# A change to a kernel

A Trainium2 kernel in Tile. Each change is traced through the code before it is run; then its result is given, and at the end why.

## The inputs

From the reference program:

~~~python
D_MODEL = 2048
BATCH = 1
SEQ = 512
DEPTH = 1
D_MIX = D_MODEL
D_SGU = D_MIX // 2
D_NA = D_MIX - D_SGU
SGU_CHUNK = 128
SGU_GROUP = 128
SGU_GROUPS = D_SGU // SGU_GROUP
NA_HEAD_DIM = 64
NA_HEADS = D_NA // NA_HEAD_DIM
GRID_W = 64
NA_KH_MAX = 8
NA_KW = 16
NA_QC = 16
NA_KC = NA_QC + NA_KW
IN_SPLITS = (D_SGU, 2 * D_SGU, 3 * D_SGU, 3 * D_SGU + D_NA, 3 * D_SGU + 2 * D_NA, 3 * D_SGU + 3 * D_NA)
D_IN = 3 * D_SGU + 4 * D_NA
DEEPNORM_ALPHA = (2 * DEPTH) ** 0.25
DEEPNORM_BETA = (8 * DEPTH) ** -0.25
ADA_SCALE = 0.1
LN_EPS = 1e-5
kernel_name = "hybrid_sgu_natten_deepnorm_adaln"
_first_inputs = setup_inputs
_narrow_inputs = setup_inputs
_drawn_inputs = setup_inputs
def setup_inputs(seed: int = 0) -> dict:
    key = jax.random.key(seed)
    ks = jax.random.split(key, 14)
    f32 = jnp.float32
    n = lambda k, s: jax.random.normal(k, s, f32)
    return {
        "x": n(ks[0], (BATCH, SEQ, D_MODEL)),
        "c": n(ks[1], (BATCH, D_MODEL)),
        "w_ada": n(ks[2], (DEPTH, D_MODEL, 3 * D_MODEL)) * (D_MODEL ** -0.5) * ADA_SCALE,
        "b_ada": n(ks[3], (DEPTH, 3 * D_MODEL)) * 0.01,
        "w_in": n(ks[4], (DEPTH, D_MODEL, D_IN)) * (D_MODEL ** -0.5),
        "sgu_norm_g": 1.0 + 0.02 * n(ks[5], (DEPTH, D_SGU)),
        "sgu_norm_b": 0.02 * n(ks[6], (DEPTH, D_SGU)),
        "w_spatial": n(ks[7], (DEPTH, SGU_GROUPS, SGU_CHUNK, SGU_CHUNK)) * (SGU_CHUNK ** -0.5),
        "b_spatial": 1.0 + 0.02 * n(ks[8], (DEPTH, SGU_GROUPS, SGU_CHUNK)),
        "rpb": 0.1 * n(ks[9], (DEPTH, NA_HEADS, 2 * NA_KH_MAX - 1, 2 * NA_KW - 1)),
        "w_out": n(ks[10], (DEPTH, D_MIX, D_MODEL)) * (D_MIX ** -0.5) * DEEPNORM_BETA,
        "ln_g": 1.0 + 0.02 * n(ks[11], (DEPTH, D_MODEL)),
        "ln_b": 0.02 * n(ks[12], (DEPTH, D_MODEL)),
    }
def setup_inputs(seed=0):
    import zlib
    import numpy as np
    out = dict(_first_inputs(seed))
    spreads = {}
    factors = {'b_ada': 8.0,
     'sgu_norm_g': 8.0,
     'sgu_norm_b': 8.0,
     'b_spatial': 8.0,
     'rpb': 8.0,
     'ln_g': 2.905,
     'ln_b': 2.906}
    for name, (base, spread) in spreads.items():
        noise = np.random.default_rng([zlib.crc32(name.encode()), seed]).standard_normal(out[name].shape)
        drawn = base * np.exp(spread * noise) if base else spread * noise
        out[name] = __import__('jax').numpy.asarray(drawn.astype(out[name].dtype))
    for name, factor in factors.items():
        out[name] = (out[name] * factor).astype(out[name].dtype)
    return out
def setup_inputs(seed=0):
    out = dict(_narrow_inputs(seed))
    wider = {'sgu_norm_g': 5.23,
     'sgu_norm_b': 5.03,
     'b_spatial': 5.85,
     'rpb': 4.42,
     'ln_g': 3.27,
     'ln_b': 3.27}
    for name, times in wider.items():
        mean = out[name].mean()
        out[name] = (mean + times * (out[name] - mean)).astype(out[name].dtype)
    return out
def setup_inputs(seed=0):
    import zlib
    import numpy as np
    out = dict(_drawn_inputs(seed))
    spreads = {}
    factors = {}
    for name, (base, spread) in spreads.items():
        noise = np.random.default_rng([zlib.crc32(name.encode()), seed]).standard_normal(out[name].shape)
        drawn = base * np.exp(spread * noise) if base else spread * noise
        out[name] = __import__('jax').numpy.asarray(drawn.astype(out[name].dtype))
    for name, factor in factors.items():
        out[name] = (out[name] * factor).astype(out[name].dtype)
    return out
~~~

## The kernel

This version passes the check below. Parts that the changes do not touch are left out, as marked.

~~~python
from contextlib import ExitStack
import concourse.bass as bass
import concourse.tile as tile
from concourse import mybir
from concourse.masks import make_identity
from concourse._compat import with_exitstack
F32 = mybir.dt.float32
F32R = mybir.dt.float32r
AF = mybir.ActivationFunctionType
ALU = mybir.AluOpType
AX = mybir.AxisListType
PSUM = bass.MemoryType.PSUM
P = 128
D = 2048
T = 512
NK = D // P
NT = T // P
ALPHA = 2.0 ** 0.25
EPS = 1e-5
DH = 64
RPB_LEN = 512
COL_U, COL_V, COL_ZA = 0, 1024, 2048
COL_Q, COL_K, COL_VB, COL_ZB = 3072, 4096, 5120, 6144
RAW = 4
RAWG = 2
ADA = 6
SETS = 3
V, U, ZA, VZ0, KQ0 = range(5)
SEGMENTS = [([0], [VZ0, V, U, ZA, KQ0]), ([1], [VZ0, V, U, ZA, KQ0]), ([2], [VZ0, V, U, ZA, KQ0]), ([3], [VZ0, V, U, ZA, KQ0]),
            ([4, 5], [VZ0, V, U, ZA, KQ0]), ([6, 7], [KQ0, V, U, VZ0, ZA])]
BEFORE_LAST = 5 * 6
AHEAD, PER_PAIR = 16, 16
LASTS = [0, 0, 1, 1, 1, 1, 1, 0, 1, 0]
PACE_FIRST = (1.5, 18)
PACES = [(1.2, 2.95), (1.2, 3.15), (1.2, 3.3), (1.2, 3.15)]
PACE_GATE = (1.6, 2)
SPLIT = [1280, 1280, 1280, 1536]
QUERIES = [(0, 192), (64, 320), (192, 448), (320, 512)]
SLOTS = [0, 192, 448, 704, 896]
def run(main, side, pace=1, start=0):
    for i, _ in enumerate(main):
        if i >= start:
            for _ in range(int((i - start + 1) / pace) - int((i - start) / pace)):
                next(side, None)
    for _ in side:
        pass
@with_exitstack
def hybrid_kernel(ctx: ExitStack, tc: tile.TileContext, x, c, w_ada, b_ada_cols, b_gate, w_in,
                  sgu_g, sgu_b, w_sp, b_sp, rpb, band_mask, w_out, ln_g, ln_b, out):
    nc = tc.nc
    pin = tc.keep_in_program_order
    const = ctx.enter_context(tc.tile_pool(name="const", bufs=1))
    wst = ctx.enter_context(tc.tile_pool(name="wst", bufs=3))
    ps_m = ctx.enter_context(tc.tile_pool(name="ps_m", bufs=4, space=PSUM))
    ps_x = ExitStack()
    ps_a = ps_x.enter_context(tc.tile_pool(name="ps_a", bufs=1, space=PSUM))
    rings = {"x": [ps_x.enter_context(tc.tile_pool(name="ps_x", bufs=2, space=PSUM))], "m": [ps_m]}
    turn = [0]
    def bank(ring="x"):
        turn[0] += ring == "m"
        pool = rings[ring][turn[0] % 5 == 0 if len(rings[ring]) > 1 else 0]
        return pool.tile([P, T], F32, name="ps" + ring, tag=ring)
    x_v = x.rearrange("(n p) d -> n p d", p=P)
# ... lines 64 to 67 left out
    c_sb = const.tile([P, NK], F32, name="c_sb")
    nc.sync.dma_start(out=c_sb, in_=c)
    bada = const.tile([P, 2, NK], F32, name="bada")
    nc.scalar.dma_start(out=bada, in_=b_ada_cols.rearrange("p (s k) -> p s k", s=2))
    nc.vector.tensor_scalar(out=bada[:, 1, :], in0=bada[:, 1, :], scalar1=1.0, scalar2=None, op0=ALU.add)
    one = const.tile([P, 1], F32, name="one")
    nc.vector.memset(one, 1.0)
    mask = const.tile([P, 160], F32, name="mask")
    nc.scalar.dma_start(out=mask, in_=band_mask)
    nc.scalar.activation(out=c_sb, in_=c_sb, func=AF.Silu)
    ident = const.tile([P, P], F32, name="ident")
    make_identity(nc, ident)
    mhalf = const.tile([P, 16], F32, name="mhalf")
    nc.vector.memset(mhalf, -0.5)
    h_hi = const.tile([P, NK, T], F32R, name="h_hi")
    h_lo = const.tile([P, NK, T], F32R, name="h_lo")
    gate1 = const.tile([P, D], F32, name="gate1")
    def tok(t):
        return slice(t * P, (t + 1) * P)
    def rsqrt_var(var, n, rstd):
        t = wst.tile([P, n], F32, name="vareps", tag="vareps", bufs=2)
        nc.vector.tensor_scalar(out=t, in0=var, scalar1=EPS, scalar2=None, op0=ALU.add)
        nc.gpsimd.tensor_tensor(out=rstd, in0=t, in1=mhalf[:, :n], op=ALU.pow)
    plan = []
    loaded = []
    ready = []
    at = [0, 0]
# ... lines 95 to 97 left out
    def plan_group(src, pieces, ks, lo):
        for k0 in ks:
            plan.append((src, k0, pieces, lo))
    def gate_part(step):
        return step // 2, slice((step % 2) * 1024, (step % 2 + 1) * 1024)
    def pump():
        while True:
            gate = at[0] < len(plan) and isinstance(plan[at[0]], int)
            room = (RAWG if gate else RAW) - sum(g == gate for g, _ in loaded)
            w_room = at[0] < len(plan) and room > 0
            a_room = bool(ada_before) and len(ada_tiles) < ADA
            if a_room and (ada_before[0] <= at[0] or not w_room):
                ada_load[0](ada_tiles)
                ada_before.pop(0)
            elif w_room and (not ada_before or ada_before[0] > at[0]):
                load_w()
            else:
                return
    def load_w():
        what = plan[at[0]]
        at[0] += 1
        if isinstance(what, int):
            j, cs = gate_part(what)
            raw = hold[0].tile([P, 1024], F32, name="rawg", tag="rawg", bufs=RAWG)
            nc.sync.dma_start(out=raw, in_=w_ada_v[:, j, 2 * D + cs.start:2 * D + cs.stop])
        else:
            src, k0, pieces, _ = what
            raw = wst.tile([P, 1024], F32, name="raw", tag="raw", bufs=RAW)
            o = 0
            for c0, w in pieces:
                nc.sync.dma_start(out=raw[:, o:o + 2 * w].rearrange("p (k w) -> p k w", k=2), in_=src[:, k0:k0 + 2, c0:c0 + w])
                o += 2 * w
        loaded.append((isinstance(what, int), raw))
    def split_w():
        pump()
        if not loaded:
            load_w()
        what = plan[at[1]]
        at[1] += 1
        raw = loaded.pop(0)[1]
        if isinstance(what, int):
            j, cs = gate_part(what)
            nc.vector.scalar_tensor_tensor(out=gate1[:, cs], in0=raw, scalar=c_sb[:, j:j + 1], in1=gate1[:, cs],
                                           op0=ALU.mult, op1=ALU.add)
            return
        _, k0, pieces, lo = what
        shape = [P, 1024]
        if len(plan) - 6 < at[1] <= len(plan) - 2:
            hi = hold[0].tile(shape, F32R, name="khi", tag="khi", bufs=4)
            low = hold[0].tile(shape, F32R, name="klo", tag="klo", bufs=4)
        else:
            if at[1] <= BEFORE_LAST and at[1] % (SETS + 1) == 0:
                hi, low = [hold[0].tile(shape, F32R, name=n, tag="extra", bufs=2) for n in ("xhi", "xlo")]
            else:
                hi = wst.tile(shape, F32R, name="whi", tag="whi", bufs=SETS)
                low = wst.tile(shape, F32R, name="wlo", tag="wlo", bufs=SETS)
        nc.scalar.copy(out=hi, in_=raw)
        eng = nc.gpsimd if lo == "pool" else nc.vector
        eng.tensor_tensor(out=low, in0=raw, in1=hi.bitcast(F32), op=ALU.subtract)
        ready.append((hi, low, k0, [w for _, w in pieces]))
    def next_ws(n):
        while at[1] < len(plan) and len(ready) < depth[0] + (at[1] < BEFORE_LAST):
            split_w()
        return [ready.pop(0) for _ in range(n)]
    def next_w():
        return next_ws(1)[0]
    def mm3(ps, wl, i, kl, chan_major, first, last, part=slice(0, T), of=lambda i: slice(i, T, 4)):
        hi, lo, k0, widths = wl
        kk = k0 + kl
        col, o = i * P if chan_major else part.start, 0
        for w in widths:
            if col < w:
                break
            col, o = col - w, o + 2 * w
        cs = slice(o + kl * w + col, o + kl * w + (col + P if chan_major else part.stop))
        if chan_major:
            trip = ((hi[:, cs], h_hi[:, kk, :]), (hi[:, cs], h_lo[:, kk, :]), (lo[:, cs], h_hi[:, kk, :]))
        else:
            t_hi, t_lo = h_hi[:, kk, of(i)], h_lo[:, kk, of(i)]
            trip = ((t_hi, hi[:, cs]), (t_hi, lo[:, cs]), (t_lo, hi[:, cs]))
        for j, (a, b) in enumerate(trip):
            nc.tensor.matmul(ps, lhsT=a, rhs=b, start=first and j == 0, stop=last and j == 2)
    def mm_vz(ps, wl, i, kl, first, last):
        if i >= 2:
            mm3(ps, wl, i, kl, True, first, last)
            return
        hi, lo, k0, (w, _) = wl
        cs = slice(kl * w, (kl + 1) * w)
        for t in range(2):
            a_hi, a_lo = [h[:, k0 + kl, tok(2 * i + t)] for h in (h_hi, h_lo)]
            for j, (a, b) in enumerate(((a_hi, hi), (a_hi, lo), (a_lo, hi))):
                nc.tensor.matmul(ps[:, t * w:(t + 1) * w], lhsT=a, rhs=b[:, cs], start=first and t == 0 and j == 0,
                                 stop=last and t == 1 and j == 2)
    def project(kind, evac):
        pss = [bank("m") for _ in range(4)]
        for ch in range(8):
            wl = next_w()
            for i in range(4):
                for kl in range(2):
                    ends = ch + kl == 0, ch == 7 and kl == 1
                    if kind == "vz":
                        mm_vz(pss[i], wl, i, kl, *ends)
                    else:
                        mm3(pss[i], wl, i, kl, kind == "c", *ends)
                if ch == 7:
                    evac(i, pss[i])
                yield
    KQS = [[(COL_K + q * 256, 256), (COL_Q + q * 256, 256)] for q in range(4)]
    VZS = [[(COL_VB + q * 256, 256), (COL_ZB + q * 256, 256)] for q in range(4)]
    EVEN = list(range(0, NK, 2))
    firsts = {V: [(COL_V, 512)], U: [(COL_U, 512)], ZA: [(COL_ZA, 512)], VZ0: VZS[0], KQ0: KQS[0]}
    for pairs, order in SEGMENTS:
        for q in order:
            plan_group(w_in_v, firsts[q], [2 * pair for pair in pairs], "pool")
    for q in range(1, 4):
        for pieces in (VZS[q], KQS[q]):
            for k in EVEN:
                plan_group(w_in_v, pieces, [k], "pool" if k == 12 else "dve")
    first_gate = len(plan) - 48
    for step in range(32):
        plan.insert(first_gate + (step // 2) * 5 + 3 * (step % 2), step)
    for col in (COL_V, COL_U, COL_ZA):
        plan_group(w_in_v, [(col + 512, 512)], EVEN, "dve")
    for cg in range(4):
        plan_group(w_out_v, [(cg * 512, 512)], [8, 10, 12, 14, 0, 2, 4, 6], "dve")
    ya = ctx.enter_context(tc.tile_pool(name="ya", bufs=1))
    y_a0 = ya.tile([P, 4, T], F32, name="y_a0")
    y_a0 = [y_a0[:, i, :] for i in range(4)]
    res = []
    def vz_products(wl, last, evac=None):
        for i in range(4):
            for kl in range(2):
                mm_vz(res[i], wl, i, kl, False, last and kl == 1)
            if last:
                evac(i, res[i])
            yield
    mid = ExitStack()
    spool = mid.enter_context(tc.tile_pool(name="spool", bufs=1))
    def room(i, dtype=F32):
        return spool.tile([P, 1024], dtype, name="s", tag=f"s{i}")
    def four(*rooms):
        return [t[:, i * T:(i + 1) * T] for t in map(room, rooms) for i in range(2)]
    acc_v = four(0, 1)
    acc_z = four(2, 3)
    yb = mid.enter_context(tc.tile_pool(name="yb", bufs=1))
    y_b = [[t[:, i, :] for i in range(4)] for t in [yb.tile([P, 4, T], F32, name=f"y_b{i}") for i in range(2)]]
    accs = {V: (acc_v, False), U: (y_a0, True), ZA: (acc_z, True), KQ0: (y_b[1], True)}
    with tc.tile_pool(name="ph1", bufs=1) as ph1:
        hold[0] = ph1
        ada_groups = [(0, 1), (1, 1)] + [(k, 2) for k in EVEN[1:]]
        ada_plan = [(k0, nk, j0, 4 // nk) for k0, nk in ada_groups for j0 in range(0, NK, 4 // nk)]
        ada_at = [0]
        def load_ada(tiles):
            k0, nk, j0, step = ada_plan[ada_at[0]]
            ada_at[0] += 1
            w = nk * P
            wt = ph1.tile([P, step, 2, w], F32, name="wada", tag="ada", bufs=ADA)
            for s in range(2):
                nc.sync.dma_start(out=wt[:, :, s, :],
                                  in_=w_ada_v[:, j0:j0 + step, s * D + k0 * P:s * D + k0 * P + w])
            tiles.append(wt)
        ada_load[0] = load_ada
        for k0, nk in ada_groups:
            ada_before += [2 if k0 == 1 else 5 * k0 // 2] * (4 * nk)
        def ada_next():
            if not ada_tiles:
                pump()
            return ada_tiles.pop(0)
        modc = ph1.tile([P, 2, NK], F32, name="modc")
        xt = ph1.tile([P, NT, D], F32, name="xt")
        scratch = [gate1[:, i * T:(i + 1) * T] for i in range(4)]
        acc_ps = [ps_a.tile([P, T], F32, name=f"ada{i}") for i in range(2)]
        def ada_dve(k0, nk):
            w = nk * P
            step = 4 // nk
            part = [t[:, :2 * w].rearrange("p (s w) -> p s w", s=2) for t in acc_ps]
            for j0 in range(0, NK, step):
                wt = ada_next()
                for j in range(j0, j0 + step):
                    cj = c_sb[:, j:j + 1]
                    acc = part[j % 2]
                    if j < 2:
                        nc.vector.tensor_scalar(out=acc, in0=wt[:, j - j0], scalar1=cj, scalar2=None, op0=ALU.mult)
                    else:
                        nc.vector.scalar_tensor_tensor(out=acc, in0=wt[:, j - j0], scalar=cj, in1=acc, op0=ALU.mult, op1=ALU.add)
                pump()
                yield
            even, both = [scratch[i][:, :2 * w].rearrange("p (s w) -> p s w", s=2) for i in range(2)]
            nc.scalar.copy(out=even, in_=part[0])
            nc.vector.tensor_tensor(out=both, in0=part[1], in1=even, op=ALU.add)
            pc = acc_ps[0][:, T - 2:] if nk == 1 else bank()[:, :2 * nk]
            pc = pc.rearrange("p (s k) -> p s k", s=2)
            for s in range(2):
                for i in range(nk):
                    nc.tensor.matmul(pc[:, s, i:i + 1], lhsT=both[:, s, i * P:(i + 1) * P], rhs=one, start=True, stop=True)
            nc.vector.tensor_tensor(out=modc[:, :, k0:k0 + nk], in0=pc, in1=bada[:, :, k0:k0 + nk], op=ALU.add)
            yield
        def make_h(kk, direct=False):
            xn = xt[:, :, kk * P:(kk + 1) * P]
            h_hi_k, h_lo_k = [h[:, kk, :].rearrange("p (n k) -> p n k", n=NT) for h in (h_hi, h_lo)]
            sc, bi = modc[:, 1, kk:kk + 1], modc[:, 0, kk:kk + 1]
            if direct:
                nc.scalar.activation(out=h_hi_k, in_=xn, func=AF.Identity, scale=sc, bias=bi)
                pin(nc.vector.tensor_scalar(out=xn, in0=xn, scalar1=sc, scalar2=bi, op0=ALU.mult, op1=ALU.add))
            else:
                nc.scalar.activation(out=xn, in_=xn, func=AF.Identity, scale=sc, bias=bi)
                nc.scalar.copy(out=h_hi_k, in_=xn)
            nc.vector.tensor_tensor(out=h_lo_k, in0=xn, in1=h_hi_k.bitcast(F32), op=ALU.subtract)
        def prepare():
            for k0, nk in ada_groups:
                yield from ada_dve(k0, nk)
                for kk in range(k0, k0 + nk):
                    make_h(kk, k0 < 2)
                    yield
        prep = prepare()
        def advance(n):
            for _ in range(n):
                next(prep, None)
        mv = ph1.tile([P, NT, 2], F32, name="mv")
        rstd = ph1.tile([P, NT], F32, name="rstd")
        for n in range(NT):
            for i in range(0, D, 1024):
                nc.sync.dma_start(out=xt[:, n, i:i + 1024], in_=x_v[n][:, i:i + 1024])
        def first_norm(n):
            xn = xt[:, n, :]
            st = ph1.tile([P, 4, 6], F32, name="st", tag="st", bufs=2)
            for i in range(4):
                nc.vector.bn_stats(out=st[:, i, :], in_=xn[:, i * 512:(i + 1) * 512])
            nc.vector.bn_aggr(out=mv[:, n, :], in_=st)
            nc.gpsimd.tensor_scalar(out=mv[:, n, 0:1], in0=mv[:, n, 0:1], scalar1=-1.0, scalar2=0.0, op0=ALU.mult, op1=ALU.add)
            nc.gpsimd.tensor_scalar(out=rstd[:, n:n + 1], in0=mv[:, n, 1:2], scalar1=1.0, scalar2=EPS, op0=ALU.mult, op1=ALU.add)
            nc.gpsimd.tensor_tensor(out=rstd[:, n:n + 1], in0=rstd[:, n:n + 1], in1=mhalf[:, 0:1], op=ALU.pow)
            for q in range(4):
                cs = slice(q * T, (q + 1) * T)
                nc.gpsimd.tensor_scalar(out=xn[:, cs], in0=xn[:, cs], scalar1=mv[:, n, 0:1], scalar2=rstd[:, n:n + 1],
                                        op0=ALU.add, op1=ALU.mult)
                pt = bank("m").rearrange("p (i k) -> p i k", i=4)
                for i in range(4):
                    nc.tensor.transpose(pt[:, i, :], xn[:, q * T + i * P:q * T + (i + 1) * P], ident)
                nc.scalar.copy(out=xn[:, cs].rearrange("p (i k) -> p i k", i=4), in_=pt)
                yield
        for n in range(NT - 1):
            for _ in first_norm(n):
                pass
        lasts = first_norm(NT - 1)
        for what in LASTS:
            next(prep if what else lasts, None)
        res += [bank("m") for _ in range(4)]
        turn[0] = 4
        def sum_evac(q, i, ps, first):
            acc = accs[q][0][i]
            if first:
                nc.scalar.copy(out=acc, in_=ps)
            elif q in (ZA, KQ0):
                part = scratch[2 + i % 2]
                nc.scalar.copy(out=part, in_=ps)
                nc.gpsimd.tensor_tensor(out=acc, in0=part, in1=acc, op=ALU.add)
            else:
                nc.vector.tensor_tensor(out=acc, in0=ps, in1=acc, op=ALU.add)
        def sums(q, wls, i, first):
            ps = bank()
            for n, wl in enumerate(wls):
                for kl in range(2):
                    mm3(ps, wl, i, kl, accs[q][1], n + kl == 0, n == len(wls) - 1 and kl == 1)
                if n < len(wls) - 1:
                    yield
            sum_evac(q, i, ps, first)
            yield
        def first_segment():
            wz, wv = next_ws(2)
            for i in range(4):
                mm_vz(res[i], wz, i, 0, True, False)
            two = [bank() for _ in range(2)]
            for i in range(2):
                mm3(two[i], wv, i, 0, False, True, False)
            advance(6)
            for i in range(4):
                mm_vz(res[i], wz, i, 1, False, False)
            yield
            for i in range(2):
                mm3(two[i], wv, i, 1, False, False, True)
                sum_evac(V, i, two[i], True)
                yield
            for i in range(2, 4):
                yield from sums(V, [wv], i, True)
            for q in SEGMENTS[0][1][2:]:
                wls = next_ws(1)
                for i in range(4):
                    yield from sums(q, wls, i, True)
        def segment(s):
            pairs, order = SEGMENTS[s]
            for q in order:
                if q == VZ0:
                    for _ in pairs:
                        yield from vz_products(next_w(), False)
                else:
                    wls = next_ws(len(pairs))
                    for i in range(4):
                        yield from sums(q, wls, i, False)
        steps, taken, total = 0, 0, 11 * (len(EVEN) - 1)
        for s in range(len(SEGMENTS) - 1):
            for _ in (segment(s) if s else first_segment()):
                steps += 1
                at_least = steps * 11 / AHEAD if steps <= AHEAD else 11 + (steps - AHEAD) * 11 / PER_PAIR
                while taken < min(total, int(at_least)):
                    advance(1)
                    taken += 1
        advance(total)
    ps_x.close()
    ps_x = ExitStack()
    rings["x"][0] = ps_x.enter_context(tc.tile_pool(name="ps_x1", bufs=4, space=PSUM))
    nc.gpsimd.memset(gate1, 0.0)
    nc.scalar.dma_start(out=gate1[0:1, :], in_=b_gate)
    def sgu(half, v, y, gB, bB, wsT, bs, sv):
        hs = slice(half * 512, (half + 1) * 512)
        wsT, bs, sv = [t.rearrange("p (g q) -> p g q", g=4) for t in (wsT, bs, sv)]
        nc.scalar.dma_start(out=gB, in_=sgu_g[:, hs].to_broadcast([P, 512]))
        nc.scalar.dma_start(out=bB, in_=sgu_b[:, hs].to_broadcast([P, 512]))
        nc.scalar.dma_start(out=wsT, in_=w_sp[:, half * 4:(half + 1) * 4, :])
        nc.scalar.dma_start(out=bs, in_=b_sp[:, hs].rearrange("o (g p) -> o g p", g=4).to_broadcast([P, 4, P]))
        for n in range(4):
            mvs = wst.tile([P, 4, 2], F32, name="mvs", tag="mvs", bufs=2)
            rs = wst.tile([P, 4], F32, name="rss", tag="rss", bufs=2)
            st = wst.tile([P, 4, 6], F32, name="sts", tag="sts", bufs=2)
            for g in range(4):
                nc.vector.bn_stats(out=st[:, g, :], in_=v[n][:, tok(g)])
                nc.vector.bn_aggr(out=mvs[:, g, :], in_=st[:, g, :])
            rsqrt_var(mvs[:, :, 1], 4, rs)
            yield
            for g in range(4):
                nc.vector.tensor_scalar(out=v[n][:, tok(g)], in0=v[n][:, tok(g)], scalar1=mvs[:, g, 0:1],
                                        scalar2=rs[:, g:g + 1], op0=ALU.subtract, op1=ALU.mult)
            nc.gpsimd.tensor_tensor(out=v[n], in0=v[n], in1=gB, op=ALU.mult)
            nc.gpsimd.tensor_tensor(out=v[n], in0=v[n], in1=bB, op=ALU.add)
            yield
        yield
        for g in range(4):
            ps = bank()
            for n in range(4):
                nc.tensor.matmul(ps[:, tok(n)], lhsT=v[n][:, tok(g)], rhs=wsT[:, g, :], start=True, stop=True)
            nc.vector.tensor_tensor(out=sv, in0=ps.rearrange("p (n q) -> p n q", n=4),
                                    in1=bs[:, g:g + 1, :].to_broadcast([P, 4, P]), op=ALU.add)
            yg = y[g].rearrange("p (q n) -> p n q", n=4)
            nc.vector.tensor_tensor(out=yg, in0=sv, in1=yg, op=ALU.mult)
            yield
    att_ctx = ExitStack()
    att = att_ctx.enter_context(tc.tile_pool(name="att", bufs=2))
    hold[0] = att
    def evac_kq(kq):
        k2, klo, q2 = kq
        half = [slice(0, 64), slice(64, 128)]
        def f(i, ps):
            pr = i % 2
            for hd in range(2):
                own, other = half[hd], half[1 - hd]
                if i < 2:
                    t = k2[:, 2 * pr + hd, :]
                    nc.scalar.copy(out=t[own], in_=ps[own])
                    nc.scalar.copy(out=t[other], in_=ps[own])
                    nc.vector.tensor_tensor(out=klo[own, 2 * pr + hd, :], in0=ps[own], in1=t[own].bitcast(F32), op=ALU.subtract)
                else:
                    t = q2[:, 2 * pr + hd, :]
                    nc.scalar.copy(out=t[own], in_=ps[own])
                    nc.vector.tensor_tensor(out=t[other], in0=ps[own], in1=t[own].bitcast(F32), op=ALU.subtract)
        return f
    def y_slot(qi, pr):
        return y_b[qi // 2][(qi % 2) * 2 + pr]
    def evac_vz(qi, vb):
        def f(i, ps):
            if i >= 2:
                nc.scalar.activation(out=y_slot(qi, i - 2), in_=ps, func=AF.Silu)
            else:
                nc.scalar.copy(out=vb[:, 2 * i:2 * i + 2, :], in_=ps.rearrange("p (t c) -> p t c", t=2))
        return f
    v_hi = att.tile([P, 4, 4, P], F32R, name="v_hi", bufs=1)
    v_lo = att.tile([P, 4, 4, 64], F32R, name="v_lo", bufs=1)
    nc.vector.memset(v_hi[:, :, :, 64:].bitcast(F32), 1.0)
    klo = att.tile([P, 4, T], F32R, name="klo", bufs=1)
    for hd in range(2):
        nc.gpsimd.memset(klo[64 - 64 * hd:128 - 64 * hd, hd::2, :].bitcast(F32), 0.0)
    def attention(qi, kq, vb):
        k2, klo, q2 = kq
        def scores(pr, hd, s, top):
            h = 2 * pr + hd
            tt = att.tile([P, 256], F32, name="tt", tag="tt")
            nc.scalar.dma_start(out=tt, in_=rpb[qi * 4 + h])
            bm = att.tile([P, 640], F32, name="bm", tag="bm", bufs=2)
# ... lines 485 to 504 left out
        def ends(a):
            n = a.shape[-1] // 64
            return a.rearrange("p (i k) -> p i k", k=64)[:, 0:n:n - 1]
        def maxima(top, out):
            nc.vector.transpose(out, top)
            r = att.tile([P, 32], F32, name="r", tag="rr", bufs=1)
            nc.vector.tensor_reduce(out=r, in_=out.rearrange("p (b k) -> p b k", k=32), axis=AX.X, op=ALU.max)
            yield
            g = att.tile([32, 4, 32], F32, name="g", tag="g", bufs=1)
            for q in range(4):
                nc.vector.tensor_copy(out=g[:, q], in_=r[32 * q:32 * q + 32])
            m = att.tile([P, 32], F32, name="m", tag="m", bufs=1)
# ... lines 517 to 524 left out
        def shift(s, m):
            twice = s[:, 64:832].rearrange("p (i b k) -> p i b k", i=3, b=2)
            mid = m[:, 64:448].rearrange("p (i o k) -> p i o k", i=3, o=1).to_broadcast([P, 3, 2, P])
            nc.gpsimd.tensor_tensor(out=twice, in0=twice, in1=mid, op=ALU.subtract)
            nc.gpsimd.tensor_tensor(out=ends(s), in0=ends(s), in1=ends(m), op=ALU.subtract)
        def values(pr, hd, hi, lo, sums):
            h = 2 * pr + hd
            ps = bank()
            for t in range(4):
                q, sl = slice(*QUERIES[t]), slice(SLOTS[t], SLOTS[t + 1])
                nc.tensor.matmul(ps[:, q], lhsT=v_hi[:, t, h, :], rhs=hi[:, sl], start=t == 0, stop=False, skip_group_check=True)
                nc.tensor.matmul(ps[0:64, q], lhsT=v_lo[:, t, h, :], rhs=hi[:, sl], start=False, stop=False, skip_group_check=True)
                nc.tensor.matmul(ps[:, q], lhsT=v_hi[:, t, h, :], rhs=lo[:, sl], start=False, stop=t == 3, skip_group_check=True)
            nc.vector.transpose(sums, ps[64:128])
            return ps
        vv = vb.rearrange("p t (h c) -> p t h c", h=4)
        nc.scalar.copy(out=v_hi[:, :, :, 0:64], in_=vv)
        nc.vector.tensor_tensor(out=v_lo, in0=vv, in1=v_hi[:, :, :, 0:64].bitcast(F32), op=ALU.subtract)
        for pr in range(2):
            last = qi == 3 and pr == 1
            sc = [room(0), att.tile([P, 1024], F32, name="s", tag="vb", bufs=1) if last else room(1)]
            sc = [t[:, :SLOTS[4]] for t in sc]
            x = att.tile([P, 2, 2 * T], F32, name="x", tag="hi", bufs=1)
# ... lines 548 to 554 left out
            hi = att.tile([P, 2, 2 * T], F32R, name="hi", tag="hi", bufs=1)
# ... lines 556 to 566 left out
            w = att.tile([P, T], F32, name="w", tag="w", bufs=1)
# ... lines 568 to 571 left out
            rec = att.tile([P, 16, 1], F32, name="rec", tag="r", bufs=1)
            nc.vector.reciprocal(out=rec, in_=w.rearrange("p (b k) -> p b k", k=32)[:, :, 0:1])
            wide = att.tile([P, T], F32, name="wide", tag="hi", bufs=1)
# ... lines 575 to 580 left out
            yield
            nc.gpsimd.tensor_tensor(out=y_slot(qi, pr), in0=w, in1=y_slot(qi, pr), op=ALU.mult)
            yield
    def kq_tile():
        return (att.tile([P, 4, T], F32R, name="k2", tag="k2", bufs=1), klo,
                att.tile([P, 4, T], F32R, name="q2", tag="q2", bufs=1))
    def vb_tile():
        return att.tile([P, 4, 256], F32, name="vb", tag="vb", bufs=1)
    vb, kq = vb_tile(), kq_tile()
    def last_segment():
        pairs, order = SEGMENTS[-1]
        for q in order:
            pss = None if q == VZ0 else [bank() for _ in range(4)]
            for n, pair in enumerate(pairs):
                wl, last = next_w(), n == len(pairs) - 1
                if q == VZ0:
                    yield from vz_products(wl, last, evac_vz(0, vb))
                    continue
                for i in range(4):
                    for kl in range(2):
                        mm3(pss[i], wl, i, kl, accs[q][1], n + kl == 0, last and kl == 1)
                    if last:
                        acc = accs[q][0][i]
                        nc.vector.tensor_tensor(out=acc, in0=pss[i], in1=acc, op=ALU.add)
                        if q == KQ0:
                            evac_kq(kq)(i, acc)
                        elif q == ZA:
                            nc.scalar.activation(out=acc, in_=acc, func=AF.Silu)
                            nc.vector.tensor_tensor(out=y_a0[i], in0=y_a0[i], in1=acc, op=ALU.mult)
                        else:
                            nc.scalar.activation(out=acc, in_=acc, func=AF.Gelu)
                    yield
    run(last_segment(), sgu(0, acc_v, y_a0, *y_b[1], y_b[0][3]), *PACE_FIRST)
    ps_x.close()
    rings["x"][0] = ctx.enter_context(tc.tile_pool(name="ps_x2", bufs=3, space=PSUM))
    rings["m"].append(ctx.enter_context(tc.tile_pool(name="ps_m5", bufs=1, space=PSUM)))
    for qi in range(1, 4):
        side = attention(qi - 1, kq, vb)
        vb = vb_tile()
        def both():
            yield from project("vz", evac_vz(qi, vb))
            yield from project("c", evac_kq(next_kq))
        next_kq = kq = kq_tile()
        run(both(), side, *PACES[qi - 1])
    def gate_sum(pool):
        ones = pool.tile([P, P], F32R, name="ones")
        nc.vector.memset(ones.bitcast(F32), 1.0)
        for i in range(4):
            part = gate1[:, i * T:(i + 1) * T]
            hi, lo = [pool.tile([P, T], F32R, name=f"g{n}", tag=f"g{n}", bufs=2) for n in ("hi", "lo")]
            nc.scalar.copy(out=hi, in_=part)
            nc.vector.tensor_tensor(out=lo, in0=part, in1=hi.bitcast(F32), op=ALU.subtract)
            yield
            pg = bank()
            nc.tensor.matmul(pg, lhsT=ones, rhs=hi, start=True, stop=False)
            nc.tensor.matmul(pg, lhsT=ones, rhs=lo, start=False, stop=True)
            nc.vector.tensor_scalar(out=part, in0=pg, scalar1=1.0, scalar2=None, op0=ALU.add)
            yield
    last_att = attention(3, kq, vb)
    v1, y_a1 = [], []
    def gelu_to(tiles, rooms):
        def f(i, ps):
            if i % 2 == 0:
                tiles.extend(four(rooms[i // 2]))
            nc.scalar.activation(out=tiles[i], in_=ps, func=AF.Gelu)
        return f
    def last_two():
        yield from project("t", gelu_to(v1, (1, 3)))
        yield from project("c", gelu_to(y_a1, (0, 2)))
    run(last_two(), last_att, *PACES[3])
    att_ctx.close()
    with tc.tile_pool(name="sg1", bufs=1) as sg:
        gtiles = [sg.tile([P, 512], F32, name=f"sgp{i}") for i in range(5)]
        def gate_and_sgu():
            yield from sgu(1, v1, y_a1, *gtiles)
            yield from gate_sum(sg)
        def evac_za(i, ps):
            zt = sg.tile([P, T], F32, name="zt", tag="zt", bufs=2)
            nc.scalar.activation(out=zt, in_=ps, func=AF.Silu)
            nc.vector.tensor_tensor(out=y_a1[i], in0=y_a1[i], in1=zt, op=ALU.mult)
# ... lines 661 to 666 left out
    with tc.tile_pool(name="ph3", bufs=1) as ph3:
        xr = ph3.tile([P, NT, D], F32, name="xr")
        for n in range(NT):
            nc.scalar.dma_start(out=xr[:, n, :], in_=x_v[n])
        gl = ph3.tile([P, D], F32, name="gl")
        bl = ph3.tile([P, D], F32, name="bl")
        nc.scalar.dma_start(out=gl, in_=ln_g.to_broadcast([P, D]))
        nc.scalar.dma_start(out=bl, in_=ln_b.to_broadcast([P, D]))
        st = ph3.tile([P, NT, 5, 6], F32, name="st3")
        mv = ph3.tile([P, NT, 2], F32, name="mv3")
        rs = ph3.tile([P, NT], F32, name="rs3")
        hold[0] = ph3
        def evac_o(t, c0, ps, n):
            cs = slice(c0, c0 + ps.shape[-1])
            tmp = ph3.tile([P, T], F32, name="tmpo", tag="tmpo", bufs=2)[:, :ps.shape[-1]]
            nc.vector.tensor_tensor(out=tmp, in0=ps, in1=gate1[:, cs], op=ALU.mult)
            nc.vector.scalar_tensor_tensor(out=xr[:, t, cs], in0=xr[:, t, cs], scalar=ALPHA, in1=tmp, op0=ALU.mult, op1=ALU.add)
            nc.vector.bn_stats(out=st[:, t, n, :], in_=xr[:, t, cs])
        def finish(t):
            nc.vector.bn_aggr(out=mv[:, t, :], in_=st[:, t, :5 if t == NT - 1 else 4])
            rsqrt_var(mv[:, t, 1:2], 1, rs[:, t:t + 1])
            nb = ph3.tile([P, 1], F32, name="nb", tag="nb", bufs=2)
# ... lines 689 to 702 left out
        def out_w(ch):
            wl = next_w()
            return wl[:2] + (2 * ch,) + wl[3:]
        WHOLE, HALVES = [slice(0, T)], [slice(0, T // 2), slice(T // 2, T)]
# ... lines 707 to 710 left out
            def products(t, i, wl, ch):
                for kl in range(2):
                    mm3(pss[t][i], wl, t, kl, False, ch + kl == 0, ch == 7 and kl == 1, parts[t][i], tok)
            def evac(t, i):
                evac_o(t, cg * T + parts[t][i].start, pss[t][i], cg + i)
# ... lines 716 to 734 left out
_INS = ["x", "c", "w_ada", "b_ada_cols", "b_gate", "w_in", "sgu_g", "sgu_b", "w_sp", "b_sp", "rpb", "band_mask", "w_out", "ln_g", "ln_b"]
def _band_mask(np):
    m = np.full((8, 16, 80), -1e30, np.float32)
    for c in range(16):
        for o, first, n, edge in ((0, 0, 24, range(8)), (24, -8, 32, ()), (56, -8, 24, range(8, 16))):
            for i in range(n):
                q = first + i
                if q in edge or -8 <= c - q <= 7:
                    m[:, c, o + i] = 0.0
    return np.broadcast_to(_keys(m).reshape(128, 10, 1, 8), (128, 10, 2, 8)).reshape(128, 160)
def _keys(a):
    rest = a.shape[2:]
    return a.reshape(4, 2, 2, 8, -1).transpose(2, 1, 3, 0, 4).reshape(128, *rest)
# ... lines 748 to 775 left out
def kernel(**inputs):
# ... lines 777 to 782 left out
    for name in _INS:
        a = _np.ascontiguousarray(laid[name])
        arrays[f"in_{name}_dram"] = a
        args.append(nc.dram_tensor(f"in_{name}_dram", a.shape, mybir.dt.from_np(a.dtype), kind="ExternalInput").ap())
    args.append(nc.dram_tensor("out_0_dram", (512, 2048), F32, kind="ExternalOutput").ap())
# ... lines 788 to 793 left out
~~~

## The check

Each version is built for the chip and then run in the instruction-level simulator with its race detector on. The run must end, and the outputs must be finite and agree with the reference within bounds. A version can fail by a data race, a semaphore race, a deadlock, NaN or inf, wrong values, a read of memory that it has not written, or a refusal by the build. The simulator fills memory that was never written with NaN and refuses most reads of bytes that still belong to an earlier tile. Tile gives a tile its slot at its first write; tiles of one tag take their slots in the order in which the code first writes them, while other ready work may be reordered; a deadlock over slots is found when the kernel is built.

## Change 1, to the kernel above

~~~diff
--- before.py
+++ after.py
@@ -29,9 +29,10 @@
 SEGMENTS = [([0], [VZ0, V, U, ZA, KQ0]), ([1], [VZ0, V, U, ZA, KQ0]), ([2], [VZ0, V, U, ZA, KQ0]), ([3], [VZ0, V, U, ZA, KQ0]),
             ([4, 5], [VZ0, V, U, ZA, KQ0]), ([6, 7], [KQ0, V, U, VZ0, ZA])]
 BEFORE_LAST = 5 * 6
+FIRST_GATE = 56
 AHEAD, PER_PAIR = 16, 16
-LASTS = [0, 0, 1, 1, 1, 1, 1, 0, 1, 0]
-PACE_FIRST = (1.5, 18)
+LASTS = [1, 1, 0, 0, 0, 0, 1, 1, 1, 1]
+PACE_FIRST = (1.5, 19)
 PACES = [(1.2, 2.95), (1.2, 3.15), (1.2, 3.3), (1.2, 3.15)]
 PACE_GATE = (1.6, 2)
 SPLIT = [1280, 1280, 1280, 1536]
@@ -103,7 +104,7 @@
     def pump():
         while True:
             gate = at[0] < len(plan) and isinstance(plan[at[0]], int)
-            room = (RAWG if gate else RAW) - sum(g == gate for g, _ in loaded)
+            room = (RAWG if gate else RAW - 1) - sum(g == gate for g, _ in loaded)
             w_room = at[0] < len(plan) and room > 0
             a_room = bool(ada_before) and len(ada_tiles) < ADA
             if a_room and (ada_before[0] <= at[0] or not w_room):
@@ -137,8 +138,8 @@
         raw = loaded.pop(0)[1]
         if isinstance(what, int):
             j, cs = gate_part(what)
-            nc.vector.scalar_tensor_tensor(out=gate1[:, cs], in0=raw, scalar=c_sb[:, j:j + 1], in1=gate1[:, cs],
-                                           op0=ALU.mult, op1=ALU.add)
+            pin(nc.vector.scalar_tensor_tensor(out=gate1[:, cs], in0=raw, scalar=c_sb[:, j:j + 1], in1=gate1[:, cs],
+                                               op0=ALU.mult, op1=ALU.add))
             return
         _, k0, pieces, lo = what
         shape = [P, 1024]
@@ -213,11 +214,10 @@
         for pieces in (VZS[q], KQS[q]):
             for k in EVEN:
                 plan_group(w_in_v, pieces, [k], "pool" if k == 12 else "dve")
-    first_gate = len(plan) - 48
-    for step in range(32):
-        plan.insert(first_gate + (step // 2) * 5 + 3 * (step % 2), step)
     for col in (COL_V, COL_U, COL_ZA):
         plan_group(w_in_v, [(col + 512, 512)], EVEN, "dve")
+    for step in range(32):
+        plan.insert(FIRST_GATE + (step // 2) * 5 + 3 * (step % 2), step)
     for cg in range(4):
         plan_group(w_out_v, [(cg * 512, 512)], [8, 10, 12, 14, 0, 2, 4, 6], "dve")
     ya = ctx.enter_context(tc.tile_pool(name="ya", bufs=1))
@@ -267,31 +267,45 @@
         xt = ph1.tile([P, NT, D], F32, name="xt")
         scratch = [gate1[:, i * T:(i + 1) * T] for i in range(4)]
         acc_ps = [ps_a.tile([P, T], F32, name=f"ada{i}") for i in range(2)]
-        def ada_dve(k0, nk):
-            w = nk * P
-            step = 4 // nk
-            part = [t[:, :2 * w].rearrange("p (s w) -> p s w", s=2) for t in acc_ps]
-            for j0 in range(0, NK, step):
+        def ada_tensor(kk):
+            pc = [t[:, T - 2 + kk:T - 1 + kk] for t in acc_ps]
+            for j0 in range(0, NK, 4):
                 wt = ada_next()
-                for j in range(j0, j0 + step):
-                    cj = c_sb[:, j:j + 1]
-                    acc = part[j % 2]
+                for j in range(j0, j0 + 4):
+                    for s in range(2):
+                        nc.tensor.matmul(pc[s], lhsT=wt[:, j - j0, s, :], rhs=c_sb[:, j:j + 1], start=j == 0, stop=j == NK - 1)
+                pump()
+                yield
+            for s in range(2):
+                nc.vector.tensor_tensor(out=modc[:, s, kk:kk + 1], in0=pc[s], in1=bada[:, s, kk:kk + 1], op=ALU.add)
+            yield
+        def ada_vector(k0, before):
+            even, both = scratch[:2]
+            for j0 in range(0, NK, 2):
+                wt = ada_next()
+                for j in range(j0, j0 + 2):
+                    cj, acc = c_sb[:, j:j + 1], acc_ps[j % 2]
                     if j < 2:
                         nc.vector.tensor_scalar(out=acc, in0=wt[:, j - j0], scalar1=cj, scalar2=None, op0=ALU.mult)
                     else:
-                        nc.vector.scalar_tensor_tensor(out=acc, in0=wt[:, j - j0], scalar=cj, in1=acc, op0=ALU.mult, op1=ALU.add)
+                        nc.vector.scalar_tensor_tensor(out=even if j == NK - 2 else acc, in0=wt[:, j - j0], scalar=cj, in1=acc,
+                                                       op0=ALU.mult, op1=ALU.add)
                 pump()
                 yield
-            even, both = [scratch[i][:, :2 * w].rearrange("p (s w) -> p s w", s=2) for i in range(2)]
-            nc.scalar.copy(out=even, in_=part[0])
-            nc.vector.tensor_tensor(out=both, in0=part[1], in1=even, op=ALU.add)
-            pc = acc_ps[0][:, T - 2:] if nk == 1 else bank()[:, :2 * nk]
-            pc = pc.rearrange("p (s k) -> p s k", s=2)
+                if j0 == 2 * (k0 > 4):
+                    yield from before
+            nc.vector.tensor_tensor(out=both, in0=acc_ps[1], in1=even, op=ALU.add)
+            yield
+        def ada_end(k0):
+            pc = bank()[:, :4].rearrange("p (s k) -> p s k", s=2)
             for s in range(2):
-                for i in range(nk):
-                    nc.tensor.matmul(pc[:, s, i:i + 1], lhsT=both[:, s, i * P:(i + 1) * P], rhs=one, start=True, stop=True)
-            nc.vector.tensor_tensor(out=modc[:, :, k0:k0 + nk], in0=pc, in1=bada[:, :, k0:k0 + nk], op=ALU.add)
-            yield
+                for i in range(2):
+                    nc.tensor.matmul(pc[:, s, i:i + 1], lhsT=scratch[1][:, (2 * s + i) * P:(2 * s + i + 1) * P], rhs=one, start=True, stop=True)
+            nc.vector.tensor_tensor(out=modc[:, :, k0:k0 + 2], in0=pc, in1=bada[:, :, k0:k0 + 2], op=ALU.add)
+            yield
+            for kk in range(k0, k0 + 2):
+                make_h(kk)
+                yield
         def make_h(kk, direct=False):
             xn = xt[:, :, kk * P:(kk + 1) * P]
             h_hi_k, h_lo_k = [h[:, kk, :].rearrange("p (n k) -> p n k", n=NT) for h in (h_hi, h_lo)]
@@ -304,17 +318,22 @@
                 nc.scalar.copy(out=h_hi_k, in_=xn)
             nc.vector.tensor_tensor(out=h_lo_k, in0=xn, in1=h_hi_k.bitcast(F32), op=ALU.subtract)
         def prepare():
-            for k0, nk in ada_groups:
-                yield from ada_dve(k0, nk)
-                for kk in range(k0, k0 + nk):
-                    make_h(kk, k0 < 2)
-                    yield
+            for kk in range(2):
+                yield from ada_tensor(kk)
+                make_h(kk, True)
+                yield
+            before = iter(())
+            for k0 in EVEN[1:]:
+                yield from ada_vector(k0, before)
+                before = ada_end(k0)
+            yield from before
         prep = prepare()
         def advance(n):
             for _ in range(n):
                 next(prep, None)
         mv = ph1.tile([P, NT, 2], F32, name="mv")
         rstd = ph1.tile([P, NT], F32, name="rstd")
+        nb = ph1.tile([P, NT], F32, name="nb")
         for n in range(NT):
             for i in range(0, D, 1024):
                 nc.sync.dma_start(out=xt[:, n, i:i + 1024], in_=x_v[n][:, i:i + 1024])
@@ -327,10 +346,15 @@
             nc.gpsimd.tensor_scalar(out=mv[:, n, 0:1], in0=mv[:, n, 0:1], scalar1=-1.0, scalar2=0.0, op0=ALU.mult, op1=ALU.add)
             nc.gpsimd.tensor_scalar(out=rstd[:, n:n + 1], in0=mv[:, n, 1:2], scalar1=1.0, scalar2=EPS, op0=ALU.mult, op1=ALU.add)
             nc.gpsimd.tensor_tensor(out=rstd[:, n:n + 1], in0=rstd[:, n:n + 1], in1=mhalf[:, 0:1], op=ALU.pow)
+            nc.gpsimd.tensor_scalar(out=nb[:, n:n + 1], in0=mv[:, n, 0:1], scalar1=rstd[:, n:n + 1], scalar2=0.0, op0=ALU.mult, op1=ALU.add)
             for q in range(4):
                 cs = slice(q * T, (q + 1) * T)
-                nc.gpsimd.tensor_scalar(out=xn[:, cs], in0=xn[:, cs], scalar1=mv[:, n, 0:1], scalar2=rstd[:, n:n + 1],
-                                        op0=ALU.add, op1=ALU.mult)
+                if q == 1:
+                    nc.scalar.activation(out=xn[:, cs], in_=xn[:, cs], func=AF.Identity, scale=rstd[:, n:n + 1], bias=nb[:, n:n + 1])
+                else:
+                    eng = nc.vector if q == 2 or q == 3 == n else nc.gpsimd
+                    eng.tensor_scalar(out=xn[:, cs], in0=xn[:, cs], scalar1=mv[:, n, 0:1], scalar2=rstd[:, n:n + 1],
+                                      op0=ALU.add, op1=ALU.mult)
                 pt = bank("m").rearrange("p (i k) -> p i k", i=4)
                 for i in range(4):
                     nc.tensor.transpose(pt[:, i, :], xn[:, q * T + i * P:q * T + (i + 1) * P], ident)
@@ -344,24 +368,24 @@
             next(prep if what else lasts, None)
         res += [bank("m") for _ in range(4)]
         turn[0] = 4
-        def sum_evac(q, i, ps, first):
+        def sum_evac(q, i, ps, seg):
             acc = accs[q][0][i]
-            if first:
+            if seg == 0:
                 nc.scalar.copy(out=acc, in_=ps)
-            elif q in (ZA, KQ0):
+            elif q == ZA and seg < 4:
                 part = scratch[2 + i % 2]
                 nc.scalar.copy(out=part, in_=ps)
                 nc.gpsimd.tensor_tensor(out=acc, in0=part, in1=acc, op=ALU.add)
             else:
                 nc.vector.tensor_tensor(out=acc, in0=ps, in1=acc, op=ALU.add)
-        def sums(q, wls, i, first):
+        def sums(q, wls, i, seg):
             ps = bank()
             for n, wl in enumerate(wls):
                 for kl in range(2):
                     mm3(ps, wl, i, kl, accs[q][1], n + kl == 0, n == len(wls) - 1 and kl == 1)
                 if n < len(wls) - 1:
                     yield
-            sum_evac(q, i, ps, first)
+            sum_evac(q, i, ps, seg)
             yield
         def first_segment():
             wz, wv = next_ws(2)
@@ -376,14 +400,14 @@
             yield
             for i in range(2):
                 mm3(two[i], wv, i, 1, False, False, True)
-                sum_evac(V, i, two[i], True)
+                sum_evac(V, i, two[i], 0)
                 yield
             for i in range(2, 4):
-                yield from sums(V, [wv], i, True)
+                yield from sums(V, [wv], i, 0)
             for q in SEGMENTS[0][1][2:]:
                 wls = next_ws(1)
                 for i in range(4):
-                    yield from sums(q, wls, i, True)
+                    yield from sums(q, wls, i, 0)
         def segment(s):
             pairs, order = SEGMENTS[s]
             for q in order:
@@ -393,12 +417,12 @@
                 else:
                     wls = next_ws(len(pairs))
                     for i in range(4):
-                        yield from sums(q, wls, i, False)
-        steps, taken, total = 0, 0, 11 * (len(EVEN) - 1)
+                        yield from sums(q, wls, i, s)
+        steps, taken, total = 0, 0, 12 * (len(EVEN) - 1)
         for s in range(len(SEGMENTS) - 1):
             for _ in (segment(s) if s else first_segment()):
                 steps += 1
-                at_least = steps * 11 / AHEAD if steps <= AHEAD else 11 + (steps - AHEAD) * 11 / PER_PAIR
+                at_least = steps * 14 / AHEAD if steps <= AHEAD else 14 + (steps - AHEAD) * 12 / PER_PAIR
                 while taken < min(total, int(at_least)):
                     advance(1)
                     taken += 1
@@ -408,7 +432,7 @@
     rings["x"][0] = ps_x.enter_context(tc.tile_pool(name="ps_x1", bufs=4, space=PSUM))
     nc.gpsimd.memset(gate1, 0.0)
     nc.scalar.dma_start(out=gate1[0:1, :], in_=b_gate)
-    def sgu(half, v, y, gB, bB, wsT, bs, sv):
+    def sgu(half, v, y, gB, bB, wsT, bs, sv, ring="x"):
         hs = slice(half * 512, (half + 1) * 512)
         wsT, bs, sv = [t.rearrange("p (g q) -> p g q", g=4) for t in (wsT, bs, sv)]
         nc.scalar.dma_start(out=gB, in_=sgu_g[:, hs].to_broadcast([P, 512]))
@@ -432,7 +456,7 @@
             yield
         yield
         for g in range(4):
-            ps = bank()
+            ps = bank(ring)
             for n in range(4):
                 nc.tensor.matmul(ps[:, tok(n)], lhsT=v[n][:, tok(g)], rhs=wsT[:, g, :], start=True, stop=True)
             nc.vector.tensor_tensor(out=sv, in0=ps.rearrange("p (n q) -> p n q", n=4),
@@ -610,7 +634,7 @@
                         else:
                             nc.scalar.activation(out=acc, in_=acc, func=AF.Gelu)
                     yield
-    run(last_segment(), sgu(0, acc_v, y_a0, *y_b[1], y_b[0][3]), *PACE_FIRST)
+    run(last_segment(), sgu(0, acc_v, y_a0, *y_b[1], y_b[0][3], "m"), *PACE_FIRST)
     ps_x.close()
     rings["x"][0] = ctx.enter_context(tc.tile_pool(name="ps_x2", bufs=3, space=PSUM))
     rings["m"].append(ctx.enter_context(tc.tile_pool(name="ps_m5", bufs=1, space=PSUM)))
~~~

### Trace

1. The hunks in order.
 - Constants: `FIRST_GATE = 56`, a new `LASTS`, and `PACE_FIRST` starting at 19.
 - `pump`: three unsplit `raw` tiles where four were allowed; the tag keeps `bufs=RAW`, which is 4.
 - `split_w`: `pin` around the gate's `scalar_tensor_tensor`.
 - `plan`: the first of the 32 gate entries moves from index 40 to 56, and the loop that inserts them now stands after the one for the V, U and ZA halves.
 - `ada_dve` becomes `ada_tensor`, `ada_vector` and `ada_end`; they touch `acc_ps`, `scratch[0:2]`, `modc` and an "x" bank.
 - `prepare`: the end of one pair runs inside the next pair.
 - `first_norm`: a new tile `nb`, and quarters spread over three engines.
 - `sum_evac`/`sums`: `seg` replaces `first`; KQ0 goes to the Vector engine, and ZA does too from segment 4.
 - Pacing: `total` is 84, with rates 14/16 and 12/16.
 - `sgu`: gains `ring`; its first call takes "m".

2. `LASTS` is `[1,1,0,0,0,0,1,1,1,1]`. Four zeros run `first_norm(3)` through q=3, whose copy precedes the yield. Six ones run `ada_tensor(0)`: four tile steps, one `modc` step, then `make_h(0, True)`. The zeros come before the last four ones, so `make_h(0)` reads finished transposes. In `first_segment`, `advance(6)` covers `ada_tensor(1)` and `make_h(1)` before the `kl=1` products. Both are in place.

3. `ada_tensor`: for kk=0 the outputs are column 510 of `ada0` (s=0) and of `ada1` (s=1); for kk=1, column 511. Can the two open groups clear each other? The Trainium skill's PSUM page says a first matmul clears the bits of its whole bank on the quadrants written. The groups sit in separate banks, so neither is hurt. The start for kk=1 clears only bits, and column 510 is complete by then. Operands are `wt[:, j - j0, s, :]`, [128,128], and `c_sb[:, j:j+1]`, [128,1], both F32 in SBUF. Four `wada` tiles are taken, matching the four planned loads for nk=1.

4. `ada_vector`: j=0 writes all of `acc_ps[0]` and j=1 all of `acc_ps[1]`, so no stale byte is summed. At j=14 the result goes to `even` from `acc_ps[0]`; at j=15 to `acc_ps[1]`; `both` adds the two, with one PSUM input. Eight tiles match eight loads. The views differ: `in0=wt[:, j - j0]` is [128,2,256] and `acc` is [128,512]. Element counts agree and the order is s-major in both; `(2 * s + i) * P` reads that layout. No printed line decides whether the builder demands equal dims, so some risk stays.

5. Does `both` survive until `ada_end`? It is `scratch[1]`, next written at the close of the following pair, whereas `ada_end` runs after that pair's j0=0 (k0=4) or j0=2 (k0 above 4). `sum_evac` uses only `scratch[2]` and `scratch[3]`. The four one-column matmuls in `pc` each start and stop on disjoint columns; a start clears bits, not data.

6. Is each h block written, in code order, before a product reads it? Prep steps after kk=1:
 - `ada_vector(2)` is 1-9; `ada_vector(4)` j0=0 is 10; `ada_end(2)` is 11-13.
 - Pair 2: vector ends at 21, then 22 and 23, end at 24-26.
 - Pair 3 ends at 38, pair 4 at 50, pair 5 at 62, pair 6 at 74, pair 7 at 84. Total 7·(9+3)=84 ✓.

 Segment 0 yields 1+2+2+12=17 steps. After step 17, `int(14.75)`=14 ≥ 13. Segments 1 to 3 take 20 steps each: after 37, 29 ≥ 26; after 57, 44 ≥ 38. After 77, 59 ≥ 50 for pair 4. Pair 5 is first read in step 82; after step 81, 14+65·0.75=62.75, taken as 62, against 62 needed. It meets exactly. Pairs 6 and 7 come after `advance(total)`.

7. PSUM slots in this phase: "m" 4, `ada0`/`ada1` 2, "x" 2, in all 8 banks. `two` holds both "x" banks across `advance(6)`; does prep ask for one there? `ada_tensor` uses `acc_ps` only. The first `ada_end` is prep step 11, reached at segment step 13, when `two` is evacuated. In segment 4 a `sums` bank stays open over a yield, and `ada_end` takes the other.

8. `pump` keeps at most 3 weights loaded against 4 slots and 2 gates against 2 slots; a popped tile's readers are emitted before the next `pump`. `ada_next` on an empty list: weights load until room is gone or the threshold is met, then `a_room` gives an ada tile. The pop never meets an empty list.

9. Gates sit at 56, 59, 61, ..., 131, 134. The plan before `w_out` is 112+32=144 entries, so every insertion is in range. `memset(gate1)` and the `b_gate` DMA precede index 56, which is past the 40 segment entries. The last gate at 134 lies before plan index 135, which is weight 103. Weights consumed up to the end of `last_two` are 40+48+16=104, so weight 103 is the last of them and forces gate 31 first. Every `rawg` is thus written and read from `att` before `att_ctx.close()`, and `gate_sum` reads complete sums. `pin` adds code order, in which each slot's readers precede its next writer, so no cycle shows.

10. `first_norm`: `mv[:, n, 0:1]` is already −mean, and `nb` is −mean·rstd, written on GpSimd before the activation. Identity gives x·rstd − mean·rstd, equal to the add-then-multiply form. `q == 3 == n` puts only the last tile's q=3 on the Vector engine. Operands are in SBUF, legal for all three. `nb` adds 16 bytes, padded, per partition.

11. `sum_evac`: `seg == 0` writes `acc` first; later segments add. KQ0 on the Vector engine reads one PSUM operand plus SBUF, and the value is the same.

12. `sgu(0, ..., "m")`: `res` fills all four "m" slots until VZ0's evacuation. Does `sgu` want one sooner? Main indices: KQ0 0-7, V 8-15, U 16-23, VZ0 24-31, ZA 32-39. Evacuations are at 28-31. The first `bank(ring)` is side step 10; `int((i-18)/1.5)` reaches 10 at i=33. It is later by two steps. V's Gelu (12-15) precedes start 19 and U's Gelu (20-23) precedes the first `yg` product; ZA's multiplication commutes with that product. `y_b[1]` as KQ0's sum is last read at 7, before its reuse.

13. `turn` leaves this phase at 8, not 4. The next "m" banks are turns 9 to 12, with 10 on `ps_m5`; later 15, 20. The fifth-bank period of five persists, and each `project` holds four. Output lines that may use banks are left out.

14. Weighing: no certain fault was found. The riskiest new access is pair 5's first product in segment 4, closed by the 62 steps taken after step 81. The `sgu` bank at main index 33 comes next, closed by `evac_vz` at 31. The unequal views in `ada_vector` leave a small chance of refusal. The forecast is a pass.

Verdict before the run: it passes the check (chance of passing: 84 in 100).

### Result

The version passed the check. It also gave the right result on a Trainium2 chip.

## Why change 1 passed

A near version read memory that it had not written, or went out of bounds:

~~~text
RuntimeError: Attempt to read data for sbuf tensor h_hi_87 (id: 12) accessed memory that's uninitialized
~~~

From that version to this one:

~~~diff
--- before.py
+++ after.py
@@ -419,9 +419,9 @@
                     for i in range(4):
                         yield from sums(q, wls, i, s)
-        steps, taken, total = 0, 0, 11 * (len(EVEN) - 1)
+        steps, taken, total = 0, 0, 12 * (len(EVEN) - 1)
         for s in range(len(SEGMENTS) - 1):
             for _ in (segment(s) if s else first_segment()):
                 steps += 1
-                at_least = steps * 11 / AHEAD if steps <= AHEAD else 11 + (steps - AHEAD) * 11 / PER_PAIR
+                at_least = steps * 14 / AHEAD if steps <= AHEAD else 14 + (steps - AHEAD) * 12 / PER_PAIR
                 while taken < min(total, int(at_least)):
                     advance(1)
~~~

Prep work must be emitted ahead of the products that read it, because a tile read before its write in code order gets no wait. `prepare()` takes 9 calls per pair in `ada_vector` and 3 in `ada_end`, so 84 for seven pairs, and each pair's end but the last runs inside the next pair. `h_hi` blocks 2 and 3 are written only in calls 12 and 13.

Segment 0 has 17 steps. This version's `14 + (steps - AHEAD) * 12 / PER_PAIR` gives 14 calls after step 17, enough for 13. Later needs are 26, 38 and 50 against 29, 44 and 59. The tightest is pair 5, first read in step 82: 62 calls needed, `int(62.75)` = 62 taken.

The near version's `11 + (steps - AHEAD) * 11 / PER_PAIR` gives `int(11.6875)` = 11 after step 17. Segment 1's first `mm_vz` then reads `h_hi[:, 2, ...]` before `make_h(2)` is emitted. The message names `h_hi` as uninitialized; that this is the access is likely, since it gives no instruction. The same rate would also leave pair 5 at 55 of 62 calls (not run). The counts come from the code, the uninitialized read from the message.

The trace in hindsight. The forecast was right, and step 6 decided it: it counted the calls for each pair and found the exact meeting at 62, a place where the near version's rate breaks, as it already does after step 17. Recounted: 17 steps in segment 0, 20 in each of the next three, ends at 13, 26, 38, 50, 62, 74 and 84, gates at 56 to 134, `sgu`'s first bank at main index 33 against the last evacuation at 31. The result settles step 4's open doubt: the builder accepted `in0` [128,2,256] with a [128,512] accumulator. Step 13 left the output lines' banks unseen; the pass covers them.

To carry over. When a change adds yields to a side generator or defers its last part into the next round, recount the pacing formula at every first read of what it writes, including a read in the middle of a segment.
